# A change to a kernel

A Trainium2 kernel in Tile. Each change is traced through the code before it is run; then its result is given, and at the end why.

## The inputs

From the reference program:

~~~python
D_MODEL = 1024
BATCH = 1
SEQ = 512
DEPTH = 2
DEC_BATCH = 8
DEC_SEQ = 1
PAST_LEN = 4096
PAGE_SIZE = 128
N_MIXERS = 2
N_POOL_LAYERS = (DEPTH + 1) // 2
N_DN_LAYERS = DEPTH // 2
POOL_WINDOWS = (2, 4, 8, 16)
N_POOL_GROUPS = len(POOL_WINDOWS)
POOL_GD = D_MODEL // N_POOL_GROUPS
POOL_BUF = max(POOL_WINDOWS) - 1
DN_HEAD_DIM = 128
DN_HEADS = D_MODEL // DN_HEAD_DIM
DN_DIM = DN_HEADS * DN_HEAD_DIM
DN_CONV = 4
DN_CHUNK = 64
DT_MIN = 0.001
DT_MAX = 0.1
D_FF = ((8 * D_MODEL // 3 + 127) // 128) * 128
FFN_CONV = 3
NORM_EPS = 1e-6
kernel_name = "hybrid_pool_gdn_convffn_step"
_drawn_inputs = setup_inputs
def setup_inputs(seed: int = 0) -> dict:
    key = jax.random.key(seed)
    ks = jax.random.split(key, 22)
    f32 = jnp.float32
    def nrm(k, shape, s):
        return jax.random.normal(k, shape, f32) * s
    dn_in_cols = 4 * DN_DIM + 2 * DN_HEADS
    dt = jnp.exp(jax.random.uniform(ks[10], (N_DN_LAYERS, DN_HEADS), f32)
                 * (math.log(DT_MAX) - math.log(DT_MIN)) + math.log(DT_MIN))
    return {
        'x_prompt': nrm(ks[0], (BATCH, SEQ, D_MODEL), 1.0),
        'x_sample': nrm(ks[1], (DEC_BATCH, DEC_SEQ, D_MODEL), 1.0),
        'state_pool_buf': nrm(ks[2], (N_POOL_LAYERS, DEC_BATCH, POOL_BUF, D_MODEL), 1.0),
        'state_dn_conv': nrm(ks[3], (N_DN_LAYERS, DEC_BATCH, DN_CONV - 1, 3 * DN_DIM), 1.0),
        'state_dn_ssm': nrm(ks[4], (N_DN_LAYERS, DEC_BATCH, DN_HEADS, DN_HEAD_DIM, DN_HEAD_DIM), DN_HEAD_DIM ** -0.5),
        'state_ffn_conv': nrm(ks[5], (DEPTH, DEC_BATCH, FFN_CONV - 1, 2 * D_FF), 1.0),
        'norm1_w': 1.0 + nrm(ks[6], (DEPTH, D_MODEL), 0.02),
        'norm2_w': 1.0 + nrm(ks[7], (DEPTH, D_MODEL), 0.02),
        'final_norm_w': 1.0 + nrm(ks[8], (D_MODEL,), 0.02),
        'pool_w': nrm(ks[9], (N_POOL_LAYERS, N_POOL_GROUPS, POOL_GD, POOL_GD), POOL_GD ** -0.5),
        'pool_scale': 1.0 + nrm(ks[11], (N_POOL_LAYERS, D_MODEL), 0.1),
        'dn_w_in': nrm(ks[12], (N_DN_LAYERS, D_MODEL, dn_in_cols), D_MODEL ** -0.5),
        'dn_conv_w': nrm(ks[13], (N_DN_LAYERS, DN_CONV, 3 * DN_DIM), DN_CONV ** -0.5),
        'dn_a_log': jnp.log(jax.random.uniform(ks[14], (N_DN_LAYERS, DN_HEADS), f32, 1.0, 16.0)),
        'dn_dt_bias': dt + jnp.log(-jnp.expm1(-dt)),
        'dn_o_norm_w': 1.0 + nrm(ks[15], (N_DN_LAYERS, DN_HEAD_DIM), 0.02),
        'dn_w_out': nrm(ks[16], (N_DN_LAYERS, DN_DIM, D_MODEL), DN_DIM ** -0.5),
        'ffn_w_up': nrm(ks[17], (DEPTH, D_MODEL, 2 * D_FF), D_MODEL ** -0.5),
        'ffn_conv_w': nrm(ks[18], (DEPTH, FFN_CONV, 2 * D_FF), FFN_CONV ** -0.5),
        'ffn_conv_b': nrm(ks[19], (DEPTH, 2 * D_FF), 0.01),
        'ffn_w_down': nrm(ks[20], (DEPTH, D_FF, D_MODEL), D_FF ** -0.5),
    }
def setup_inputs(seed=0):
    import zlib
    import numpy as np
    out = dict(_drawn_inputs(seed))
    spreads = {}
    factors = {'final_norm_w': 2.919, 'dn_o_norm_w': 7.219, 'ffn_conv_b': 6.524}
    for name, (base, spread) in spreads.items():
        noise = np.random.default_rng([zlib.crc32(name.encode()), seed]).standard_normal(out[name].shape)
        drawn = base * np.exp(spread * noise) if base else spread * noise
        out[name] = __import__('jax').numpy.asarray(drawn.astype(out[name].dtype))
    for name, factor in factors.items():
        out[name] = (out[name] * factor).astype(out[name].dtype)
    return out
~~~

## The kernel

This version passes the check below. Parts that the changes do not touch are left out, as marked.

~~~python
from contextlib import ExitStack
import concourse.bass as bass
from concourse import mybir
from concourse.masks import make_identity
F32 = mybir.dt.float32
F32R = mybir.dt.float32r
AF = mybir.ActivationFunctionType
ALU = mybir.AluOpType
AX = mybir.AxisListType
PSUM = bass.MemoryType.PSUM
DRAM = bass.MemoryType.DRAM
T, B = 512, 8
NT = T + B
HS = (slice(0, 256), slice(256, NT))
HP = (slice(256, 512), slice(512, 776))
FP = slice(256, 776)
# ... lines 17 to 19 left out
NH, NCH = 8, 4
# ... lines 21 to 33 left out
TABLES = {"exp_and_others": 0, "natural_log": 5, "natural_log_exp_and_others": 6}
# ... lines 35 to 39 left out
class Clock:
# ... lines 41 to 79 left out
    def run(self, eng, cost, ins, outs, extra=0.0, hold=False):
# ... lines 81 to 86 left out
        if eng == "POOL":
# ... lines 88 to 92 left out
            if late:
                self.at["DVE"] += late
# ... lines 95 to 120 left out
class Engine:
# ... lines 122 to 130 left out
    def _note(self, op, a, k):
# ... lines 132 to 160 left out
        elif name == "ACT":
# ... lines 162 to 169 left out
            s = {AF.Silu: 18, AF.Exp: 0, AF.Ln: 5}.get(func)
# ... lines 171 to 220 left out
    def add(self, gen, prio=0):
        self.seq += 1
        self.tasks.append([prio, self.seq, gen, ((), None, None)])
        self.tasks.sort(key=lambda x: x[:2])
# ... lines 225 to 262 left out
class Weights:
# ... lines 264 to 268 left out
    def load(self):
        if self.nd < len(self.chunks) and self.nd < self.nl + 2:
            src, n = self.chunks[self.nd]
            t = self.raw_p.tile([128, 1024], F32, "wr", bufs=2)
            self.E["SP"].dma_start(out=t[:, :n], in_=src)
# ... lines 274 to 283 left out
    def adv_lo(self, eng="DVE"):
        i = self.nl
        if i < self.nh:
# ... lines 287 to 294 left out
            self.E[eng].tensor_tensor(out=lo, in0=raw, in1=hi.bitcast(F32), op=ALU.subtract)
# ... lines 296 to 307 left out
    def done(self):
# ... lines 309 to 311 left out
def body(tc, a, o):
    nc = tc.nc
    c = Clock()
    E = {"DVE": Engine(c, nc.vector, "DVE"), "ACT": Engine(c, nc.scalar, "ACT"), "POOL": Engine(c, nc.gpsimd, "POOL"),
         "PE": Engine(c, nc.tensor, "PE"), "SP": Engine(c, nc.sync, "SP")}
# ... lines 317 to 324 left out
def _emit(tc, nc, clk, E, P, a, o):
    V, S, G, PE, SP = (E[k] for k in ("DVE", "ACT", "POOL", "PE", "SP"))
# ... lines 327 to 347 left out
    bc = lambda v, shape, axis: v.unsqueeze(axis).broadcast_to(shape)
# ... lines 349 to 353 left out
    tri = cst.tile([128, 128], F32, "tri")
    msk = cst.tile([128, 128], F32, "msk")
# ... lines 356 to 391 left out
    def act_table(name):
        if clk.table != TABLES[name]:
            nc.scalar.preload_act_table_set(name)
            clk.table = TABLES[name]
            clk.at["ACT"] = clk.at.get("ACT", 0.0) + 1.28
    def rstd_half(dst, j, parts):
# ... lines 398 to 402 left out
        act_table("natural_log_exp_and_others")
        S.activation(out=y, in_=ps[:, :n], func=AF.Ln, bias=epsc, scale=1.0 / D)
        mt = tr.tile([128, 528], F32, "nm")
        m, t = mt[:, 0:264], mt[:, 264:]
        V.tensor_scalar(out=m[:, :n], in0=ps[:, :n], scalar1=1.0 / D, scalar2=EPS, op0=ALU.mult, op1=ALU.add)
        S.activation(out=y, in_=y, func=AF.Exp, scale=-0.5)
        V.scalar_tensor_tensor(out=t[:, :n], in0=y, scalar=-0.5, in1=y, op0=ALU.mult, op1=ALU.mult)
        V.tensor_tensor(out=t[:, :n], in0=t[:, :n], in1=m[:, :n], op=ALU.mult)
        V.scalar_tensor_tensor(out=y, in0=t[:, :n], scalar=1.5, in1=y, op0=ALU.add, op1=ALU.mult)
        give(ps)
    class Resid:
# ... lines 414 to 423 left out
        def flush(self):
            if self.pend is not None:
                xl, x, w, xh = self.pend
                V.scalar_tensor_tensor(out=xl, in0=x, scalar=w, in1=xh, op0=ALU.mult, op1=ALU.subtract)
                self.pend = None
        def post(self, m, s, ps, scale=None, defer=False, old=None):
# ... lines 430 to 441 left out
            if self.spill is not None:
                SP.dma_start(out=self.spill[:, m, s], in_=x)
# ... lines 444 to 466 left out
    def up_tile(res, klast=None, halves=None, mid=None):
# ... lines 468 to 475 left out
        for j, k in order:
            ks = slice(k * 128, k * 128 + 128)
# ... lines 478 to 482 left out
        W.done()
        return ps if mid is None else None
    FULL = slice(0, NT)
# ... lines 486 to 497 left out
    def ffn_load(l, buf):
        SP.dma_start(out=buf, in_=a["ffn_buf"][l])
    def pool_mixer(pm, x, res, buf):
        xt = pm.tile([128, NTC, D], F32, "xt")
        rows = [128] * (NTC - 1) + [TAIL]
        outs = [slice(0, 128)] + [slice(128 + 113 * i, min(241 + 113 * i, T)) for i in range(NTC - 1)]
# ... lines 504 to 506 left out
        xq = [slice(2 * q, 2 * q + 2) for q in range(4)]
        for h, eng in ((slice(0, 512), SP), (slice(512, D), S)):
            eng.dma_start(out=xt[:, 0, h], in_=a["xt"][0, :, h])
        for c in range(1, NTC - 1):
            SP.dma_start(out=xt[:, c, :], in_=a["xt"][c])
        SP.dma_start(out=xsf, in_=a["xsf"])
        SP.dma_start(out=xt[:TAIL, NTC - 1, :], in_=a["xe"])
        SP.dma_start(out=vec, in_=a["vec"])
        SP.dma_start(out=pw[0], in_=a["pool_w"][0])
        wb = pm.tile([TAIL, D], F32, "wb")
        late = slice(32, TAIL)
        SP.dma_start(out=wb[late], in_=a["n1"].broadcast_to([TAIL - 32, D]))
        SP.dma_start(out=pb, in_=a["pool_buf"])
        SP.dma_start(out=x[:, xq[0], :], in_=a["x"][:, xq[0], :])
        SP.dma_start(out=pw[1], in_=a["pool_w"][1])
        SP.dma_start(out=x[:, xq[1], :], in_=a["x"][:, xq[1], :])
        W.load()
        SP.dma_start(out=x[:, xq[2], :], in_=a["x"][:, xq[2], :])
        SP.dma_start(out=x[:, xq[3], :], in_=a["x"][:, xq[3], :])
        W.load()
        SP.dma_start(out=ab_c, in_=a["ab"].broadcast_to([128, 16]))
        ffn_load(0, buf)
        act_table("natural_log_exp_and_others")
# ... lines 530 to 534 left out
        for i, t in enumerate(band):
# ... lines 536 to 539 left out
            V.tensor_tensor(out=t, in0=t, in1=ident, op=ALU.subtract)
# ... lines 541 to 545 left out
        def squares(c):
            p = slice(0, rows[c])
# ... lines 548 to 555 left out
        def scaled(c):
            p = slice(0, rows[c])
            for h in (slice(0, D),) if c else (slice(0, 512), slice(512, D)):
# ... lines 559 to 571 left out
        def diffs(c, ks=range(KD)):
            p, n = slice(0, rows[c]), outs[c].stop - outs[c].start
# ... lines 574 to 584 left out
        S.activation(out=sq, in_=xsf, func=AF.Square)
# ... lines 586 to 591 left out
        V.tensor_reduce(out=rb, in_=pss.rearrange("p (k b) -> p b k", k=KD), axis=AX.X, op=ALU.add)
        V.tensor_scalar(out=rb, in0=rb, scalar1=1.0 / D, scalar2=EPS, op0=ALU.mult, op1=ALU.add)
# ... lines 594 to 597 left out
        V.tensor_tensor(out=junk[late], in0=xt[late, NTC - 1, :], in1=wb[late], op=ALU.mult)
# ... lines 599 to 608 left out
        def samples():
            V.tensor_tensor(out=new, in0=xsf, in1=bc(rb[:], [128, KD, B], 1), op=ALU.mult)
            V.tensor_tensor(out=new, in0=new, in1=bc(vec[:, V_N1:V_N1 + KD], [128, KD, B], 2), op=ALU.mult)
            for i in range(1, 4):
                k = slice(2 * i, 2 * i + 2)
# ... lines 614 to 616 left out
            for i in range(4):
                k = slice(2 * i, 2 * i + 2)
                V.scalar_tensor_tensor(out=ds[:, k], in0=ds[:, k], scalar=0.5 ** (i + 1), in1=new[:, k], op0=ALU.mult, op1=ALU.subtract)
# ... lines 620 to 647 left out
        V.memset(msk, 0.0)
# ... lines 649 to 654 left out
        SP.dma_start(out=o["pool_p"], in_=junk[TAIL - 15:TAIL, :])
        SP.dma_start(out=o["pool_s"], in_=po)
    def t_const():
        G.affine_select(out=tri, in_=ones, pattern=[[1, 128]], compare_op=ALU.is_ge, fill=0.0, base=0, channel_multiplier=-1)
        G.affine_select(out=msk, in_=msk, pattern=[[1, 128]], compare_op=ALU.is_ge, fill=-1e30, base=0, channel_multiplier=-1)
        V.tensor_tensor(out=i32, in0=ident[:, 0:32], in1=ident[:, 32:64], op=ALU.add)
        V.tensor_tensor(out=i32, in0=i32, in1=ident[:, 64:96], op=ALU.add)
        V.tensor_tensor(out=i32, in0=i32, in1=ident[:, 96:128], op=ALU.add)
        V.tensor_tensor(out=i16, in0=i32[:32, 0:16], in1=i32[:32, 16:32], op=ALU.add)
        yield
        xi0 = tr.tile([128, NT], F32, "xi0", tag="c", bufs=3)[:, 0:256].rearrange("p (a b) -> p a b", b=8)
        V.tensor_copy(xi0, bc(i32[:], [128, 32, 8], 2))
        yield
        V.transpose(out=xi[:].rearrange("p a b -> p (a b)"), in_=xi0.rearrange("p a b -> p (a b)"))
    def ffn(l, res, buf, mk, half0):
        rstd = res.rstd
        with scope(f"ff{l}") as fp:
# ... lines 672 to 683 left out
            def finish(pend):
                k, gc = pend
                V.tensor_tensor(out=gl[:, k, :], in0=gc, in1=gh[:, k, :].bitcast(F32), op=ALU.subtract)
            for e in range(NE):
# ... lines 688 to 694 left out
                S.activation(out=c, in_=hb[:, 3:], func=AF.Identity, scale=cw(2)[:, e:e + 1], bias=col(V_FB + l * NE + e))
# ... lines 696 to 719 left out
            SP.dma_start(out=o["ffn_n"][l], in_=fo)
            SP.dma_start(out=o["ffn_o"][l], in_=st[:, 1])
            nr = mk()
            act_table("natural_log_exp_and_others")
            def down(ps, wh, wl, j, k0, k1):
                for k in range(k0, k1):
                    ks = slice((k - k0) * 128, (k - k0) * 128 + 128)
                    mm3(ps, wh[:, ks], wl[:, ks], gh[:, k, HS[j]], gl[:, k, HS[j]], k == 0, k == KF - 1)
            for m in range(KD - 1):
                ps = dense()
                for k0, k1 in DOWN:
# ... lines 731 to 733 left out
                    W.done()
                    W.adv()
                nr.post(m, FULL, ps[:, FP])
            m = KD - 1
            parts = [W.peek(i) for i in range(len(DOWN))]
            for j in range(2):
                ps = psa.tile([128, 512], F32, "ps_d", tag=f"scan{j}")[:, 0:HS[j].stop - HS[j].start]
                for i, (k0, k1) in enumerate(DOWN):
                    down(ps, *parts[i], j, k0, k1)
                    if j == 1:
                        W.done()
                        if i == 0:
                            W.adv()
                            half0(nr, 0)
                        elif i == 1:
                            W.adv_lo()
                nr.post(m, HS[j], ps)
            if l == 0:
                nr.fold(1)
            W.adv_hi()
            W.adv()
        return nr
    def t_state(fp):
        items = [(h, slice(4 * i, 4 * i + 4)) for h in range(NH) for i in range(2)]
        tiles = []
        def load():
            h, q = items[len(tiles)]
            s0, ub = (fp.tile([128, 4, 128], F32, n, bufs=2) for n in ("s0", "s_ub"))
            SP.dma_start(out=s0, in_=a["ssm"][q, h].rearrange("b d v -> d b v"))
            SP.dma_start(out=ub, in_=udr[h * B + q.start:h * B + q.stop].unsqueeze(0).broadcast_to([128, 4, 128]))
            tiles.append((s0, ub))
        load()
        for i, (h, q) in enumerate(items):
            s0, ub = tiles[i]
            yield [s0[:]], "POOL", None
            G.tensor_tensor(out=s0, in0=s0, in1=bc(absm[:, q, 0, h], [128, 4, 128], 2), op=ALU.mult)
            if i + 1 < len(items):
                yield [lambda: fp.free_at("s0", 2), lambda: fp.free_at("s_ub", 2)], None, None
                load()
            yield [ub[:]], "POOL", None
            G.tensor_tensor(out=ub, in0=ub, in1=bc(kpa[:, h, q], [128, 4, 128], 2), op=ALU.mult)
            yield [], "POOL", None
            G.tensor_tensor(out=s0, in0=s0, in1=ub, op=ALU.add)
            yield [lambda: clk.ready(s0[:]) + 1.0], None, None
            SP.dma_start(out=o["dns_s"][q, h].rearrange("b d v -> d b v"), in_=s0)
    def delta(res, r8, xb):
        with scope("oz") as ozp:
            oz = ozp.tile([128, NH, NT], F32, "oz")
            oz1 = [ozp.tile([128, NT], F32R, n) for n in ("oh1", "ol0", "ol1")]
            with scope("dn") as dp:
                oh, ol, early, x01 = delta_in(res, dp, oz, oz1, r8)
            rb = xb.__enter__()
            x = rb.tile([128, KD, NT], F32, "x2")
            for q in range(1, 4):
                SP.dma_start(out=x[:, 2 * q:2 * q + 2, :], in_=xsp[:, 2 * q:2 * q + 2, :])
            nr = Resid(x, V_N2 + 8, rb)
            act_table("natural_log_exp_and_others")
            for m in range(KD):
                wh, wl = W.peek()
                ps, n0 = early[m] if m < len(early) else ([dense_half(2 * m % 4 + j, j) for j in range(2)], 0)
                for j in range(2):
                    k = KD - 2 if m == KD - 1 and j == 1 else n0
                    out_mm(ps[j], wh, wl, oh, ol, j, n0, k)
                    if k > n0:
                        nr.stat(0)
                    out_mm(ps[j], wh, wl, oh, ol, j, k, KD)
                    nr.post(m, HS[j], ps[j], old=x01[m][:, HS[j]] if m < 2 else None)
                W.done()
                if m == KD - 1:
                    nr.fold(1)
                W.adv()
        return nr, x
    def out_mm(ps, wh, wl, oh, ol, j, k0, k1):
        for k in range(k0, k1):
            ks = slice(k * 128, k * 128 + 128)
            mm3(ps, wh[:, ks], wl[:, ks], oh[k][:, HS[j]], ol[k][:, HS[j]], k == 0, k == KD - 1)
    def delta_in(res, dp, oz, oz1, r8):
        rstd = res.rstd
        tok = [slice(c * 128, c * 128 + 128) for c in range(NCH)]
        small = lambda name, shape: dp.tile(shape, F32, name)
        g = small("g", [128, 5, 8])
        beta = small("beta", [128, 5, 8])
# ... lines 816 to 822 stand in the diff
        edr = dram.tile([32, 128], F32, "edr")
        sdr = dram.tile([8, 16], F32, "sdr")
        vs = small("vs", [128, NH, B])
        ksm = small("ksm", [128, NH, 2, B])
        so = small("so", [128, NH, B])
        vts = [dp.tile([128, 2, NCH, 128], F32, f"vt{i}") for i in range(2)]
        for v in vts:
            G.memset(v, 0.0)
        dst = dp.tile([128, 3, 24, B], F32, "dst")
        SP.dma_start(out=dst, in_=a["dn_buf"])
        dsb = dp.tile([128, 24, B], F32, "dsb")
        dtm = dp.tile([128, 24, B], F32, "dtm", tag="lx")
        cw = lambda i: vec[:, V_DC + i * 24:V_DC + i * 24 + 24]
        G.tensor_tensor(out=dsb, in0=dst[:, 0], in1=bc(cw(0), [128, 24, B], 2), op=ALU.mult)
        for i in (1, 2):
            G.tensor_tensor(out=dtm, in0=dst[:, i], in1=bc(cw(i), [128, 24, B], 2), op=ALU.mult)
            G.tensor_tensor(out=dsb, in0=dsb, in1=dtm, op=ALU.add)
        dnew = dp.tile([128, 24, 3 + B], F32, "dnew")
        wh, _ = W.peek()
        ps = [dense_half(j, j) for j in range(2)]
        wv = wh[:, 0:256].rearrange("p (k x) -> p k x", k=KD)
        for k0, k1 in ((0, KD - 1), (KD - 1, KD)):
            for j in range(2):
                for i in range(2 * k0, 2 * k1):
                    k, x = i // 2, (res.xh, res.xl)[i % 2]
                    PE.matmul(ps[j][:32], wv[:, k, :], x[:, k, HS[j]], start=(i == 0), stop=(i == 2 * KD - 1))
        res.stat(1)
        W.done()
        W.adv()
        abf = tr.tile([32, NT], F32, "abf", tag="vf", bufs=2)
        for j in range(2):
            V.tensor_tensor(out=abf[:, HS[j]], in0=ps[j][:32], in1=rstd[:32, HS[j]], op=ALU.mult)
        flags = set()
        def fix(out, in_, tmp):
            V.tensor_tensor(out=tmp, in0=in_, in1=tmp, op=ALU.subtract)
            V.tensor_scalar(out=tmp, in0=tmp, scalar1=-1e-3, scalar2=1e-3, op0=ALU.max, op1=ALU.min)
            V.scalar_tensor_tensor(out=out, in0=tmp, scalar=1.0, in1=out, op0=ALU.add, op1=ALU.mult)
        def t_ab():
            yield [abf[:], aux_free], None, aux_ok
            abt = small("abt", [128, 5, 16])
            V.memset(abt[:, 4, :], 0.0)
            V.memset(lg[:, 3, :], 0.0)
            pt = aux("pt")
            for c in range(5):
                n = 128 if c < 4 else B
                PE.matmul(pt[:n, c * 16:c * 16 + 16], abf[:, c * 128:c * 128 + n], i16, start=True, stop=True)
            x = small("ab_x", [128, 5, 8])
            e, l_, d_ = (small("ab_" + n, [128, 5, 8]) for n in "eld")
            u_ = dp.tile([128, 128], F32, "ab_u", tag="jk")[:, 0:40].rearrange("p (c x) -> p c x", x=8)
            A = small("ab_A", [128, 8])
            At = small("ab_At", [128, 8])
            yield [pt[:, 0:80]], "DVE", None
            V.tensor_copy(abt[:, 0:4, :], pt[:, 0:64].rearrange("p (c x) -> p c x", c=4))
            V.tensor_copy(abt[:B, 4, :], pt[:B, 64:80])
            give(pt)
            V.tensor_tensor(out=x, in0=abt[:, :, 0:8], in1=bc(ab_c[:, 8:16], [128, 5, 8], 1), op=ALU.add)
            V.scalar_tensor_tensor(out=e, in0=x, scalar=-1.0, in1=x, op0=ALU.mult, op1=ALU.min)
            yield [e[:]], "ACT", None
            if clk.table != TABLES["natural_log_exp_and_others"]:
                act_table("exp_and_others")
            S.activation(out=A, in_=ab_c[:, 0:8], func=AF.Exp)
            S.activation(out=e, in_=e, func=AF.Exp)
            S.activation(out=beta, in_=abt[:, :, 8:16], func=AF.Exp, scale=-1.0)
            act_table("natural_log")
            yield [e[:]], "DVE", None
            V.tensor_scalar(out=At, in0=A, scalar1=1e-37, scalar2=None, op0=ALU.max)
            V.tensor_scalar(out=u_, in0=e, scalar1=1.0, scalar2=None, op0=ALU.add)
            yield [u_], "ACT", None
            S.activation(out=At, in_=At, func=AF.Ln)
            S.activation(out=l_, in_=u_, func=AF.Ln)
            act_table("exp_and_others")
            yield [], "DVE", None
            V.tensor_scalar(out=d_, in0=u_, scalar1=-1.0, scalar2=None, op0=ALU.add)
            V.reciprocal(out=u_, in_=u_)
            V.tensor_tensor(out=d_, in0=e, in1=d_, op=ALU.subtract)
            V.tensor_tensor(out=d_, in0=d_, in1=u_, op=ALU.mult)
            yield [l_[:]], "DVE", None
            V.tensor_tensor(out=l_, in0=l_, in1=d_, op=ALU.add)
            fix(A[:], ab_c[:, 0:8], At[:])
            V.scalar_tensor_tensor(out=l_, in0=x, scalar=0.0, in1=l_, op0=ALU.max, op1=ALU.add)
            V.scalar_tensor_tensor(out=g, in0=l_, scalar=-1.0, in1=bc(A[:], [128, 5, 8], 1), op0=ALU.mult, op1=ALU.mult)
            yield [g[:], aux_free], None, aux_ok
            pg = aux("pg")
            gf = g[:, 0:4, :].rearrange("p c h -> p (c h)")
            PE.matmul(pg[:, 0:32], tri, gf, start=True, stop=True)
            PE.matmul(pg[:, 32:64], ones, gf, start=True, stop=True)
            V.tensor_copy(lg[:, 3, 0:8], g[:, 4, :])
            yield [pg[:, 0:64]], "DVE", None
            V.tensor_copy(lg[:, 0:2, :].rearrange("p a b -> p (a b)"), pg[:, 0:64])
            give(pg)
            yield [lg[:], aux_free], None, aux_ok
            pt2 = aux("pt2")
            PE.transpose(pt2[:32, 0:128], lg[:, 0, :], ident)
            V.tensor_tensor(out=lg[:, 2, :], in0=lg[:, 1, :], in1=lg[:, 0, :], op=ALU.subtract)
            yield [pt2[:32, 0:128]], "DVE", None
            gcT = dp.tile([32, 128], F32, "gcT", tag="s_ur")
# ... lines 919 to 924 stand in the diff
            S.activation(out=eg, in_=lg, func=AF.Exp)
            act_table("natural_log")
            yield [eg[:]], "DVE", None
            tmp = dp.tile([128, 4, 32], F32, "ex_t", tag="jk")
            V.tensor_scalar(out=tmp, in0=eg, scalar1=1e-37, scalar2=None, op0=ALU.max)
            V.tensor_scalar(out=beta, in0=beta, scalar1=1.0, scalar2=None, op0=ALU.add)
            V.reciprocal(out=beta, in_=beta)
            yield [tmp[:]], "ACT", None
            S.activation(out=tmp, in_=tmp, func=AF.Ln)
            act_table("exp_and_others")
            flags.add("ln")
            flags.add("silu")
            yield [tmp[:]], "DVE", None
            fix(eg[:], lg[:], tmp[:])
            yield [eg[:], aux_free], None, aux_ok
            pt3 = aux("pt3")
            PE.transpose(pt3[:32, 0:128], egc, ident)
            sab = small("sab", [8, 16])
            V.tensor_scalar(out=negc, in0=egc, scalar1=-1.0, scalar2=None, op0=ALU.mult)
            V.tensor_copy(sab[:, 0:8], eg[:B, 3, 0:8])
            V.tensor_copy(sab[:, 8:16], beta[:B, 4, :])
            flags.add("eg")
            yield [pt3[:32, 0:128]], "DVE", None
            egT = dp.tile([32, 128], F32, "egT", tag="jk")
            V.tensor_copy(egT, pt3[:32, 0:128])
            give(pt3)
            SP.dma_start(out=edr, in_=egT)
            flags.add("er")
            yield [sab[:]], None, is_done("em", 2)
            SP.dma_start(out=sdr, in_=sab)
            SP.dma_start(out=absm[:].rearrange("p b x h -> p (b x h)"),
                         in_=sdr[:].rearrange("b x -> (b x)").unsqueeze(0).broadcast_to([128, 128]))
            flags.add("sc")
        hc = lambda c, h: slice(c * 8 + h, c * 8 + h + 1)
        em, kq, U, kd, vn, vt, v, vf = {}, {}, {}, {}, {}, {}, {}, {}
        bufs = {"em": 4, "kq": KQ, "U": 4, "kd": 4, "vn": 4}
        free = dict(bufs, leaf=1, lt=1, lvl=1, sample=1, vf=2)
        done = {k: set() for k in ("em", "kq", "head", "v", "lev", "nk", "z", "ks", "vs", "o", "so", "split", "scan")}
        is_done = lambda kind, h: (lambda: h in done[kind])
        can = lambda kind, n=1: (lambda: free[kind] >= n)
        both = lambda *f: (lambda: all(x() for x in f))
        def alloc(kind, shape=(128, NCH, 128)):
            return dp.tile(list(shape), F32, kind, bufs=bufs[kind])
        def take(kind, n=1):
            assert free[kind] >= n
            free[kind] -= n
# ... lines 971 to 981 stand in the diff
            take("em", 2)
            for h in hh:
# ... lines 984 to 995 stand in the diff
            for i in (0, 1):
                yield [kq[h][:, i, :], aux_free], None, aux_ok
                pt = aux("pt")
                for c in range(NCH):
                    PE.transpose(pt[:, tok[c]], kq[h][:, i, tok[c]], ident)
                n2 = dp.tile([128, NCH], F32, "n2", bufs=4)
                if i == 0:
                    kd[h] = alloc("kd")
                for c in range(NCH):
                    yield [pt[:, tok[c]]], "ACT", None
                    jk = dp.tile([128, 128], F32, "jk")
                    S.activation(out=jk, in_=pt[:, tok[c]], func=AF.Square, accum_out=n2[:, c:c + 1])
                    if i == 0:
                        S.activation(out=kd[h][:, c, :], in_=pt[:, tok[c]], func=AF.Copy, scale=ekd[:, hc(c, h)])
                give(pt)
                yield [n2[:]], "DVE", None
                if i == 0:
                    V.tensor_scalar(out=n2, in0=n2, scalar1=EPS, scalar2=None, op0=ALU.add)
                    bg.add(t_nk(h, n2), 2)
                    r = dp.tile([128, NCH], F32, "n2r", bufs=2)
                    V.reciprocal(out=r, in_=n2)
                    V.tensor_tensor(out=sc_s[:, h, :], in0=r, in1=beta[:, 0:4, h], op=ALU.mult)
                else:
                    V.tensor_scalar(out=epsq[:, h, :], in0=n2, scalar1=EPS, scalar2=EPS * 128.0, op0=ALU.add, op1=ALU.mult)
            yield [edr[:]], None, both(lambda: "er" in flags, can("vn"))
            take("vn")
            vn[h] = alloc("vn")
            SP.dma_start(out=vn[h], in_=edr[:].rearrange("(c h) i -> h c i", h=8)[h].unsqueeze(0).broadcast_to([128, NCH, 128]))
            yield [], None, both(is_done("em", h), can("U"))
            take("U")
            U[h] = alloc("U")
            for c2 in range(2):
                yield [kq[h][:], aux_free], None, aux_ok
                pk = aux("pk")
                for q in range(2):
                    c = 2 * c2 + q
                    PE.matmul(pk[:, q * 256:q * 256 + 256], kq[h][:, 0, tok[c]], kq[h][:, :, tok[c]], start=True, stop=True)
                for q in range(2):
                    c = 2 * c2 + q
                    yield [pk[:, q * 256:q * 256 + 256], em[h][:, c, :], sc_s[:, h, :]], "DVE", None
                    V.scalar_tensor_tensor(out=U[h][:, c, :], in0=pk[:, q * 256:q * 256 + 128], scalar=sc_s[:, h, c:c + 1],
                                           in1=em[h][:, c, :], op0=ALU.mult, op1=ALU.mult)
                yield [], "DVE", None
                V.tensor_tensor(out=em[h][:, 2 * c2:2 * c2 + 2, :], in0=em[h][:, 2 * c2:2 * c2 + 2, :],
                                in1=pk[:].rearrange("p (q x) -> p q x", q=2)[:, :, 128:], op=ALU.mult)
                give(pk)
            yield [vn[h][:]], "DVE", None
            V.tensor_tensor(out=kq[h][:, 1, 0:T], in0=kq[h][:, 1, 0:T], in1=vn[h][:].rearrange("p c x -> p (c x)"), op=ALU.mult)
            done["head"].add(h)
        def t_nk(h, n2):
            yield [n2[:]], "POOL", None
            G.tensor_tensor(out=nk[:, h, :], in0=n2, in1=half[:, 0:NCH], op=ALU.pow)
            done["nk"].add(h)
        def t_v(h):
            yield [], None, both(lambda: h in vf, is_done("head", h), is_done("nk", h))
            yield [vf[h][:], nk[:, h, :], aux_free], None, aux_ok
            pt = aux("pt")
            for c in range(NCH):
                PE.transpose(pt[:, tok[c]], vf[h][:, tok[c]], ident)
            free["vf"] += 1
            for c in range(NCH):
                yield [pt[:, tok[c]]], "ACT", None
                S.activation(out=vn[h][:, c, :], in_=pt[:, tok[c]], func=AF.Copy, scale=nk[:, h, c:c + 1])
            give(pt)
            done["v"].add(h)
        def t_leaf(pair):
            hh = (2 * pair, 2 * pair + 1)
            yield [], None, both(is_done("head", hh[0]), is_done("head", hh[1]), can("leaf"))
            take("leaf")
            uc = dp.tile([128, 32, 8], F32, "uc")
            for i, h in enumerate(hh):
                for b in range(4):
                    p = slice(32 * b, 32 * b + 32)
                    yield [U[h][:]], "ACT", None
                    S.copy(uc[p].rearrange("p i x -> p x i")[:, 4 * i:4 * i + 4], U[h][p, :, 32 * b:32 * b + 32])
            x = dp.tile([128, 8, 32], F32, "lx")
            S.copy(x, xi)
            yield [uc[:], x[:]], "DVE", None
            L = dp.tile([128, 32, 32], F32, "lL")
            V.transpose(out=L, in_=bc(uc[:], [128, 32, 4, 8], 2))
            for j in range(31, 0, -1):
                i0 = j // 4
                n = 8 - i0
                if j == 31:
                    yield [L[:], x[:]], "POOL", can("lt")
                    take("lt")
                else:
                    yield [], "POOL", None
                t = dp.tile([128, 8, 32], F32, "lt")
                G.tensor_tensor(out=t[:, i0:, 0:j], in0=bc(L[:, j, 0:j], [128, n, j], 1),
                                in1=bc(x[:, i0:, j], [128, n, j], 2), op=ALU.mult)
                G.tensor_tensor(out=x[:, i0:, 0:j], in0=x[:, i0:, 0:j], in1=t[:, i0:, 0:j], op=ALU.subtract)
            yield [x[:]], "DVE", can("lvl")
            take("lvl")
            vr = dp.tile([128, 8, 4, 8], F32, "lvr", tag="uc")
            V.transpose(out=vr[:].rearrange("p a r x -> p (a r x)"), in_=x[:].rearrange("p a b -> p (a b)"))
            vc = dp.tile([128, 8, 32], F32, "lvc")
            S.copy(vc[:].rearrange("p x (a r) -> p a r x", r=4), vr)
            yield [vc[:]], "DVE", None
            wc = dp.tile([128, 8, 32], F32, "lwc")
            V.transpose(out=wc[:].rearrange("p a b -> p (a b)"), in_=vc[:].rearrange("p a b -> p (a b)"))
            free["leaf"] += 1
            yield from levels(hh, vc, wc)
            free["lvl"] += 1
        def lite(t0):
            clk.lite = 2 * clk.at["PE"] - t0
        def levels(hh, vc, wc):
            yield [], None, lambda: hh[0] < 4 or (hh[0] - 4 in done["scan"] and hh[0] - 3 in done["scan"])
            v = vts[hh[0] // 2 % 2]
            y2 = dp.tile([128, 2 * NCH, 64], F32, "wy", tag="dst")
            w11 = y2[:64]
            ysb = dp.tile([128, 2 * NCH, 32], F32, "ly", tag="lt")
            vv = v[:].rearrange("p h c x -> p (h c) x")
            N2 = 2 * NCH
            pv = lambda t, s, n: t[s, 0:N2 * n].rearrange("p (c x) -> p c x", c=N2)
            u = lambda q: U[hh[q // NCH]][:, q % NCH, :]
# ... lines 1112 to 1116 left out
            for q in range(N2):
                for i in (0, 2):
                    s0, s1 = slice(32 * i, 32 * i + 32), slice(32 * i + 32, 32 * i + 64)
# ... lines 1120 to 1122 left out
            for i in (0, 2):
                s1 = slice(32 * i + 32, 32 * i + 64)
# ... lines 1125 to 1129 left out
            def second(i, q):
                s0, s1 = slice(32 * i, 32 * i + 32), slice(32 * i + 32, 32 * i + 64)
                PE.matmul(p2[s0, q * 32:q * 32 + 32], ysb[s1, q, :], vc[s1, q, :], start=True, stop=True)
            s1 = slice(32, 64)
# ... lines 1134 to 1140 left out
            yield [w11], "DVE", None
            for b in range(2):
                p = slice(32 * b, 32 * b + 32)
                V.tensor_copy(w11[p, :, p], wc[p])
            s1 = slice(32, 64)
# ... lines 1146 to 1148 left out
            for i in (2, 0):
                s0, s1 = slice(32 * i, 32 * i + 32), slice(32 * i + 32, 32 * i + 64)
# ... lines 1151 to 1154 left out
            lo, hi = slice(0, 64), slice(64, 128)
            hq = lambda i: range(NCH * i, NCH * i + NCH)
            pq = lambda s, i: p3[s, 256 * i:256 * i + 256].rearrange("p (c x) -> p c x", c=NCH)
# ... lines 1158 to 1165 left out
            yield [], "DVE", None
            for b in (2, 3, 0, 1):
                p = slice(32 * b, 32 * b + 32)
                V.tensor_copy(vv[p, :, p], vc[p])
            yield [p3[hi, 0:256]], "ACT", None
            S.copy(y2[hi, 0:NCH], pq(hi, 0))
            yield [y2[hi, 0:NCH], v[hi], lambda: clk.lite], None, None
            t0 = clk.at["PE"]
            for q in hq(0):
                fourth(q)
                third(q + NCH)
# ... lines 1177 to 1179 left out
            S.copy(y2[hi, NCH:], pq(hi, 1))
            yield [], "ACT", None
            S.activation(out=vv[lo, 0:NCH, hi], in_=pq(lo, 0), func=AF.Copy, scale=-1.0)
            vt[hh[0]] = v[:, 0]
            done["lev"].add(hh[0])
            yield [y2[hi, NCH:], lambda: clk.lite], None, None
# ... lines 1186 to 1190 left out
            S.activation(out=vv[lo, NCH:, hi], in_=pq(lo, 1), func=AF.Copy, scale=-1.0)
            give(p3)
            vt[hh[1]] = v[:, 1]
            done["lev"].add(hh[1])
        outs = set()
        def t_scan(h):
            yield [], None, both(is_done("lev", h), is_done("v", h), lambda: h < 2 or h - 2 in done["o"])
            slot = h % 2
            ot = dp.tile([128, NCH, 128], F32, f"ot{slot}")
            ms = dp.tile([128, NCH], F32, f"ms{slot}")
            st_ = None
            for c in range(NCH):
                yield [st_[:] if c else vt[h], lambda: psa.free_at(f"scan{slot}", 1)], None, None
                p = psa.tile([128, 3, 128], F32, "p_s", tag=f"scan{slot}")
                if c:
                    PE.matmul(p[:, 0, :], kq[h][:, 0, tok[c]], st_, start=True, stop=True)
                    yield [p[:, 0, :]], "DVE", None
                    rho = dp.tile([128, 128], F32, f"rho{slot}")
                    V.scalar_tensor_tensor(out=rho, in0=p[:, 0, :], scalar=negc[:, hc(c, h)], in1=vn[h][:, c, :],
                                           op0=ALU.mult, op1=ALU.add)
                    rho = rho[:]
                else:
                    rho = vn[h][:, 0, :]
# ... lines 1214 to 1221 left out
                yield [p[:, 2, :]], "DVE", None
                sn = dp.tile([128, 128], F32, f"S{slot}", bufs=2)
                if c:
                    V.scalar_tensor_tensor(out=sn, in0=st_, scalar=egl[:, hc(c, h)], in1=p[:, 2, :], op0=ALU.mult, op1=ALU.add)
# ... lines 1226 to 1228 left out
            SP.dma_start(out=o["dns_p"][h], in_=st_)
            for k in ("kd", "vn"):
                free[k] += 1
            bg.add(t_norm(h, ot, ms), PN)
            done["scan"].add(h)
        def t_out(h, c, ut, st_, ot, ms):
# ... lines 1235 to 1238 left out
            PE.matmul(p[:, 0:128], em[h][:, c, :], ut, start=(c == 0), stop=True)
            if c == NCH - 1:
                free["em"] += 1
# ... lines 1242 to 1248 left out
        def t_norm(h, ot, ms):
            yield [ms[:]], "DVE", lambda: (h, NCH - 1) in outs
            V.scalar_tensor_tensor(out=ms, in0=ms, scalar=1.0 / 128, in1=epsq[:, h, :], op0=ALU.mult, op1=ALU.add)
            yield [ms[:]], "POOL", None
            G.tensor_tensor(out=ms, in0=ms, in1=half[:, 4:4 + NCH], op=ALU.pow)
            yield [ms[:]], "DVE", None
            V.tensor_tensor(out=ot, in0=ot, in1=bc(ms[:], [128, NCH, 128], 2), op=ALU.mult)
            yield [ot[:], aux_free], None, aux_ok
            pt = aux("pt")
            for c in range(NCH):
                PE.transpose(pt[:, tok[c]], ot[:, c, :], ident)
            yield [pt[:], oz[:, h, 0:T]], "DVE", None
            give(pt)
            if h in done["z"]:
# ... lines 1263 to 1265 left out
            done["o"].add(h)
        def t_split(h):
# ... lines 1268 to 1270 left out
            V.tensor_tensor(out=ol[h], in0=oz[:, h, :], in1=oh[h].bitcast(F32), op=ALU.subtract)
            done["split"].add(h)
        def rsqrt_rows(p, n, c, mul, add):
# ... lines 1274 to 1278 left out
            yield [r[:]], "DVE", None
# ... lines 1280 to 1282 left out
        def t_sample(pair):
            hh = (2 * pair, 2 * pair + 1)
            hs2 = slice(2 * pair, 2 * pair + 2)
            yield [], None, both(lambda: "sc" in flags, is_done("ks", hh[0]), is_done("ks", hh[1]), can("sample"))
# ... lines 1287 to 1291 left out
            s0 = load(hh[0])
            yield [ksm[:, hs2]], "DVE", None
# ... lines 1294 to 1298 left out
            yield [sq[:], pr[:], aux_free], "DVE", aux_ok
# ... lines 1300 to 1304 left out
            yield [], None, both(is_done("vs", hh[0]), is_done("vs", hh[1]))
            yield [s0[:], aux_free], None, aux_ok
            p = aux("p_q")
            for i in range(2):
                if i:
                    yield [lambda: clk.last(s0[:].tensor.name)], None, None
                    s0 = load(hh[1])
# ... lines 1312 to 1332 left out
            yield [p[:]], "DVE", None
# ... lines 1334 to 1338 left out
            yield [], "DVE", None
            V.tensor_tensor(out=u_, in0=u_, in1=al, op=ALU.mult)
            V.tensor_tensor(out=u_, in0=vs[:, hs2, :], in1=u_, op=ALU.subtract)
# ... lines 1342 to 1345 left out
            yield [], "DVE", None
# ... lines 1347 to 1350 left out
            yield [t2[:], aux_free], "DVE", aux_ok
# ... lines 1352 to 1356 left out
            SP.dma_start(out=udr[2 * B * pair:2 * B * pair + 2 * B], in_=ur)
            d = yield from rsqrt_rows(p, 16, 128, 1.0 / 128, EPS)
            yield [d, aux_free], "DVE", aux_ok
# ... lines 1360 to 1364 left out
            for h in hh:
                bg.add(t_sout(h), 0.5)
            free["sample"] += 1
        def t_sout(h):
# ... lines 1369 to 1371 left out
            done["so"].add(h)
# ... lines 1373 to 1383 left out
        def t_post(i, n, hb, dst_ap, fin, pre):
            yield [hb[:]], "ACT", pre
            dst_ap = dst_ap() if callable(dst_ap) else dst_ap
            if n < 24:
                c = tr.tile([128, NT], F32, "c", bufs=3)
                S.activation(out=c, in_=hb[:, 3:], func=AF.Copy, scale=cw(3)[:, n:n + 1])
                for j in (2, 1, 0):
                    yield [c[:]] if j == 2 else [], "DVE", None
# ... lines 1392 to 1398 left out
                yield [c[:]], "ACT", lambda: "silu" in flags
                S.activation(out=dst_ap, in_=c, func=AF.Silu)
            elif n - 24 not in done["o"]:
                S.activation(out=dst_ap, in_=hb[:, 3:], func=AF.Silu)
            else:
                c = tr.tile([128, NT], F32, "c", bufs=3)
                S.activation(out=c, in_=hb[:, 3:], func=AF.Silu)
                yield [c[:]], "DVE", None
# ... lines 1407 to 1415 left out
        def t_lo():
            while W.nl < last:
                yield [lambda: clk.ready(W.hi[W.nl][:]) + 0.1], "DVE", lambda: W.nl < W.nh
# ... lines 1419 to 1422 left out
        SP.dma_start(out=o["dnc_o"], in_=dst[:, 1:3])
# ... lines 1424 to 1442 left out
        for pair in range(NH // 2):
            hh = (2 * pair, 2 * pair + 1)
# ... lines 1445 to 1448 left out
            for h in hh:
# ... lines 1450 to 1454 left out
                def fin(i, h=h):
                    G.tensor_copy(ksm[:, h, i, :], kq[h][:, i, T:])
                    if i:
                        done["kq"].add(h)
                        done["ks"].add(h)
                tile_(8 + h, kq[h][:, 0, :], lambda h=h, f=fin: f(0, h))
                tile_(h, kq[h][:, 1, :], lambda h=h, f=fin: f(1, h))
            for h in hh:
# ... lines 1463 to 1466 left out
                def fin(h=h):
                    G.tensor_copy(vs[:, h, :], v[h][:, T:])
                    done["vs"].add(h)
                    vf[h] = v[h]
                tile_(16 + h, get, fin, can("vf"))
            for h in range(sum(GATES[:pair]), sum(GATES[:pair + 1])):
                tile_(24 + h, oz[:, h, :], lambda h=h: done["z"].add(h))
        n_in = idx[0]
        bg.until(lambda: n_in - 1 in posted and n_in - 2 in posted)
        SP.dma_start(out=o["dnc_n"], in_=dnew)
# ... lines 1477 to 1480 left out
        for m in range(2):
            t = tr.tile([128, NT], F32, "x01", tag="c", bufs=3)
            SP.dma_start(out=t, in_=xsp[:, m, :])
# ... lines 1484 to 1506 left out
    def final(r, j):
        r.stat(j, j == 0)
        n = HS[j].stop - HS[j].start
        for i, (k0, k1) in enumerate(FINAL):
            x = x2[:, k0:k1, HS[j]]
            V.tensor_tensor(out=x, in0=x, in1=bc(r.rstd[:, HS[j]], [128, k1 - k0, n], 1), op=ALU.mult)
            (S if i % 2 else SP).dma_start(out=o["y"][:, k0:k1, HS[j]], in_=x)
# ... lines 1514 to 1580 left out
~~~

## The check

Each version is built for the chip and then run in the instruction-level simulator with its race detector on. The run must end, and the outputs must be finite and agree with the reference within bounds. A version can fail by a data race, a semaphore race, a deadlock, NaN or inf, wrong values, a read of memory that it has not written, or a refusal by the build. The simulator fills memory that was never written with NaN and refuses most reads of bytes that still belong to an earlier tile. Tile gives a tile its slot at its first write; tiles of one tag take their slots in the order in which the code first writes them, while other ready work may be reordered; a deadlock over slots is found when the kernel is built.

## Change 1, to the kernel above

~~~diff
--- before.py
+++ after.py
@@ -816,7 +816,7 @@
         lg = small("lg", [128, 4, 32])
         eg = small("eg", [128, 4, 32])
         gcl, (egc, egl, ekd) = lg, (eg[:, i] for i in range(3))
-        negc = small("negc", [128, 32])
+        negc, ngc = small("negc", [128, 32]), small("ngc", [128, 32])
         epsq = small("epsq", [128, NH, NCH])
         sc_s, nk = small("sc_s", [128, NH, NCH]), small("nk", [128, NH, NCH])
         gdr = dram.tile([32, 128], F32, "gdr")
@@ -919,6 +919,7 @@
             V.tensor_copy(gcT, pt2[:32, 0:128])
             give(pt2)
             SP.dma_start(out=gdr, in_=gcT)
+            V.tensor_scalar(out=ngc, in0=lg[:, 0, :], scalar1=-1.0, scalar2=None, op0=ALU.mult)
             flags.add("gc")
             bg.add(t_em(0), 0)
             yield [lg[:]], "ACT", None
@@ -971,11 +972,6 @@
         def main_take(kind):
             bg.until(can(kind))
             take(kind)
-        def em_exp(hh):
-            act_table("exp_and_others")
-            for h in hh:
-                S.activation(out=em[h], in_=em[h], func=AF.Exp)
-                done["em"].add(h)
         def t_em(pair):
             hh = (2 * pair, 2 * pair + 1)
             yield [gdr[:], lambda: dp.free_at("em", bufs["em"])], None, both(lambda: "gc" in flags, can("em", 2))
@@ -984,12 +980,14 @@
                 em[h] = alloc("em")
                 SP.dma_start(out=em[h], in_=gdr[:].rearrange("(c h) i -> h c i", h=8)[h].unsqueeze(0).broadcast_to([128, NCH, 128]))
             for h in hh:
+                yield [em[h][:]], "ACT", lambda: "ln" in flags
+                act_table("exp_and_others")
                 for c in range(NCH):
-                    yield [em[h][:]] if c == 0 else [], "DVE", None
-                    V.scalar_tensor_tensor(out=em[h][:, c, :], in0=em[h][:, c, :], scalar=gcl[:, 0, hc(c, h)], in1=msk,
-                                           op0=ALU.subtract, op1=ALU.min)
-            yield [em[hh[1]][:]], "ACT", lambda: "ln" in flags
-            em_exp(hh)
+                    S.activation(out=em[h][:, c, :], in_=em[h][:, c, :], func=AF.Exp, bias=ngc[:, hc(c, h)])
+            for h in hh:
+                yield [em[h][:]], "DVE", None
+                V.scalar_tensor_tensor(out=em[h], in0=em[h], scalar=1.0, in1=bc(tri[:], [128, NCH, 128], 1), op0=ALU.min, op1=ALU.mult)
+                done["em"].add(h)
         def t_head(h):
             yield [], None, both(is_done("kq", h), can("kd"), lambda: "eg" in flags)
             take("kd")
~~~

### Trace

1. The diff, hunk by hunk.
   - Hunk 1 adds `ngc`, a `[128, 32]` F32 tile under its own tag in `dp`, 128 bytes per partition.
   - Hunk 2 adds a VectorE write of `ngc` from `lg[:, 0, :]`, after the DMA to `gdr` and before `flags.add("gc")`.
   - Hunk 3 removes `em_exp`, which selected the table, ran one Exp per head and marked `done["em"]`.
   - Hunk 4 replaces subtract/min against `msk` followed by Exp. Now four Exps per head take bias `ngc`, and one VectorE operation does min with 1.0 and multiply by `tri`. It touches tag `em`, the `ln` flag, the ACT table and `done["em"]`. No PSUM bank or hand-written semaphore is touched.

2. Is `ngc` written before its first read, under that name? Its only writer is `V.tensor_scalar(out=ngc, in0=lg[:, 0, :], scalar1=-1.0, ...)`, which fills all 128 rows and 32 columns. Its source was filled by `V.tensor_copy(lg[:, 0:2, :]..., pg[:, 0:64])`, 2 x 32 columns. The first `t_em` is added two lines after the `ngc` write, and every `t_em` waits for `"gc" in flags`. Program order is therefore write, then read. Tile derives the VectorE-to-ScalarE wait from the access, so this closes.

3. Are the bias columns the right ones? `hc(c, h)` is column `c * 8 + h`. `gf` is rearranged `"p c h -> p (c h)"`, so head 0 chunk 0 takes column 0, head 3 chunk 2 takes 19 and head 7 chunk 3 takes 31. The removed operand `gcl[:, 0, hc(c, h)]` was the same column of `lg`, since `gcl` is `lg`. The Trainium skill's ScalarE page gives `func(scale * in + bias)` with a per-partition bias operand, so element `[j, i]` becomes `exp(gc_i - gc_j)`. The sign and index are right.

4. Does `tri` keep the same triangle as `msk`? Both use `pattern=[[1, 128]]`, `is_ge`, `channel_multiplier=-1`. Element `[p, i]` is kept where `i - p >= 0`. `tri` holds 1 there and 0 elsewhere, while `msk` held 0 and -1e30. For row 0 all columns stay; for row 64, columns 64 to 127; for row 127, column 127 alone. `tri` is already the stationary operand of `PE.matmul(pg[:, 0:32], tri, gf, ...)`, earlier in `t_ab` than any `t_em`. `bc(tri[:], [128, NCH, 128], 1)` turns `[128, 128]` into `[128, 1, 128]` and repeats it over four chunks. Shapes agree with `em[h]`, and both SBUF inputs start at partition 0, so no quadrant difference arises.

5. Can the new yields stall the tasks or reuse a slot wrongly? Pair 0 takes two of four `em` slots, allocates both, loads both, then runs Exp on heads 0 and 1, then the VectorE step on each. Pair 3 does the same on slots freed in `t_out`. `ln` was already required before Exp, and `t_ab` sets it without waiting on `em`. `is_done("em", 2)` is asked for only later, before the `sdr` DMA. `done["em"]` is now added after the VectorE operation is emitted, so `t_head` reads the final bytes. `act_table` runs after each resume and its four Exps follow without a yield, so another task cannot change the table between them. No cycle appears.

6. Are operands and space in order? Each Exp reads and writes the same `[128, 128]` SBUF slice in place with a `[128, 1]` F32 bias. The VectorE operation has the immediate 1.0, one SBUF tensor and one broadcast SBUF tensor. Growth is 128 bytes and the left-out allocations make a total impossible to form. The only printed call of `em_exp` is removed with its definition.

7. What values enter Exp now? Formerly `min` against `msk` came first, so every masked element was at most -1e30 and every kept element at most 0. Exp could not exceed 1. Now masked elements with `i < j` enter with `gc_i - gc_j`. `g` is `-A * softplus(a + dt_bias)`, so `gc` falls along a chunk and that difference is positive. The largest is near `j = 127, i = 0`: the sum of 127 decays.

8. Can that sum pass about 88.7, where fp32 exp overflows? `dn_a_log` gives A between 1 and 16, and `dn_dt_bias` is the inverse softplus of dt between 0.001 and 0.1. With `a` near unit variance, the mean softplus is roughly 1.6 dt. Passing 88.7 over 127 steps needs A * dt above about 0.44. At A = 16 that is dt above 0.0275, about 28 percent of the log-uniform range; at A = 8 it is dt above 0.055, about 13 percent. Averaged over A from 1 to 16, about 13 percent of heads pass, so among eight heads at least one passes with chance about 1 - 0.87^8 = 0.67. The upper corner of such a head's `em` becomes +inf.

9. Does the inf reach an output? The next operation computes `min(inf, 1.0) = 1.0`, then `1.0 * 0 = 0`. No `inf * 0` occurs and no NaN follows. Kept elements are at most 1 up to rounding, so the clip leaves them right, and the outputs would be finite. Yet between the ScalarE write and the VectorE operation the stored `em` bytes hold inf. The check's list includes an inf that turns up on the way. Nothing bounds the Exp input: the bound is applied after the write.

10. Does the surrounding code keep Exp and Ln inside the finite range elsewhere? `V.tensor_scalar(out=tmp, in0=eg, scalar1=1e-37, ..., op0=ALU.max)` precedes Ln so that an underflowed `eg` does not give -inf, which shows that `lg` near -85 and below is provided for. Mask fill is -1e30, not -inf. The changed path is the one printed place where large positive exponents reach Exp.

11. Weighing. Ordering, indices, allocation and masking all close. The remaining fault is Exp taken before the mask, which writes inf in `em[h][:, c, :]` for any head whose chunk decays by more than about 88.7. With these draws that is more likely than not, and it would hold on every schedule. If no drawn head reaches it, or an intermediate inf is tolerated, the results agree. The forecast is an inf on the way, ahead of a pass.

Verdict before the run: it produces NaN or inf (chance of passing: 40 in 100).

### Result

The version produced NaN or inf.

~~~text
NonfiniteError: dt.float32@em_5270_set:[[512, 128], [1, 128]]_acted has 244 nonfinite elements, 1.4892578125%
~~~

## Trying a fix

Steps 7 to 9 found it. The message names `em_5270_set`: an access of 128 rows by 128 columns, one chunk of `em[h]`, and 244 of its 16384 elements are 1.4892578125%. Exp with bias `ngc` overflows in the masked corner, and the min comes only afterwards. The bound must precede Exp.

~~~diff
--- before.py
+++ after.py
@@ -981,4 +981,8 @@
                 SP.dma_start(out=em[h], in_=gdr[:].rearrange("(c h) i -> h c i", h=8)[h].unsqueeze(0).broadcast_to([128, NCH, 128]))
             for h in hh:
+                yield [em[h][:]], "DVE", None
+                V.tensor_tensor(out=em[h], in0=em[h],
+                                in1=bc(lg[:, 0, :].rearrange("p (c h) -> p h c", h=8)[:, h, :], [128, NCH, 128], 2), op=ALU.min)
+            for h in hh:
                 yield [em[h][:]], "ACT", lambda: "ln" in flags
                 act_table("exp_and_others")
~~~

VectorE now writes `min(gc_i, gc_j)`, so adding `ngc` gives at most 0 and Exp gives at most 1. Kept elements stay the same up to rounding, and `tri` clears the rest. Row 0 of `lg` is not rewritten later, and no tile is added. The remaining risks are the strided column view under `bc`, and a second fault that the first error stopped from showing, such as in the order of work. Both look small. Chance of passing: 88 in 100.

The patched version passed the check.

The run confirms that bounding the exponent before Exp removes the nonfinite elements and that the strided column view builds; the patched version was not run on a chip. It removes the overflow itself, though by fp32 arithmetic the masked elements of `em` end at 0 with or without it. The `ngc` bias and the `tri` mask stay, but each head now takes a second VectorE operation, ahead of Exp. The later `op0=ALU.min` with 1.0 no longer clips anything beyond Exp's own approximation error and could go.

## Why change 1 failed

The deciding rule comes from the check and the message: an inf that Exp writes on the way fails, even if it is clipped later. Before the change, `op0=ALU.subtract, op1=ALU.min` against `msk` stood ahead of Exp, so masked elements entered it at or below -1e30 and kept ones at or below 0. On a chip, min(inf, 1.0) * 0 gives 0 by fp32 arithmetic, so likely only the checker objects.

The trace in hindsight. Step 7 decided it, by noting that masked elements now enter Exp with a positive difference; steps 8 and 9 carried it to the stored inf. One detail is false: step 8 puts the inf in the "upper corner" of `em`, but with j the partition the largest exponents are at j near 127 and i near 0, as step 7 says, which is the lower left corner, below the kept triangle.

Recounted: 88.7 / 127 is 0.698, and over 1.6 it is 0.44; at A = 16 the dt limit 0.0275 leaves 28 percent of the log range, at A = 8 the limit 0.055 leaves 13 percent; the average over A is 13 percent, and 1 - 0.87^8 is 0.67.

Step 8 estimated the draws rather than computing them. The result settles that a drawn chunk does pass the limit. Step 11's doubt, whether "an intermediate inf is tolerated", is settled too: it is not. The pass of the patched version bears out the rest of the change: the sign and column of `ngc` in step 3 and the triangle of `tri` in step 4 hold.

To carry over. When a change moves a mask or clip from before an Exp to after it, bound the exponent over the elements that the mask will discard, using the real input ranges, because the check here rejects an inf in the Exp's own result, also where a later operation would clip it.
